# Rescheduling the per-head q/k/v convolution, Silu and L2-norm work across the ACT, DVE and PE streams of the pipelined gated-delta-net loop

A Trainium2 kernel in raw Bass, reviewed for correctness before it was run.

## The reference

~~~python
import math
import jax, jax.numpy as jnp
from jax import lax
import numpy as np
D_MODEL = 1024
BATCH = 1
SEQ = 512
DEPTH = 2
N_MIXERS = 2
N_GDN_LAYERS = (DEPTH + 1) // 2
N_DIFF_LAYERS = DEPTH // 2
GDN_HEADS = 8
GDN_DK = 128
GDN_DV = 128
GDN_QK = GDN_HEADS * GDN_DK
GDN_V = GDN_HEADS * GDN_DV
GDN_CONV = 4
GDN_CHUNK = 64
GDN_IN = 2 * GDN_QK + 2 * GDN_V + 2 * GDN_HEADS
DIFF_HEADS = 8
DIFF_HD = D_MODEL // (2 * DIFF_HEADS)
DIFF_IN = 3 * D_MODEL
DIFF_Q_BLOCK = 128
ROPE_THETA = 10000.0
FFN_HIDDEN = 2816
FFN_CONV = 3
DEEPNORM_ALPHA = (2.0 * DEPTH) ** 0.25
DEEPNORM_BETA = (8.0 * DEPTH) ** -0.25
LN_EPS = 1e-5
RMS_EPS = 1e-6
kernel_name = "hybrid_gdn_diffattn_convffn_deepnorm"
def layer_norm(x, g, b):
    xf = x.astype(jnp.float32)
    mu = jnp.mean(xf, -1, keepdims=True)
    var = jnp.mean(jnp.square(xf - mu), -1, keepdims=True)
    return ((xf - mu) * lax.rsqrt(var + LN_EPS)).astype(x.dtype) * g + b
def rms_norm(x, w):
    xf = x.astype(jnp.float32)
    return (xf * lax.rsqrt(jnp.mean(xf * xf, -1, keepdims=True) + RMS_EPS)).astype(x.dtype) * w
def l2_norm(x):
    xf = x.astype(jnp.float32)
    return xf * lax.rsqrt(jnp.sum(xf * xf, -1, keepdims=True) + RMS_EPS)
def causal_dwconv(x, w):
    K = w.shape[0]
    T = x.shape[1]
    xp = jnp.pad(x, ((0, 0), (K - 1, 0), (0, 0)))
    y = xp[:, K - 1:K - 1 + T] * w[K - 1]
    for j in range(K - 1):
        y = y + xp[:, j:j + T] * w[j]
    return y
def rope_tables(positions, head_dim):
    inv_freq = ROPE_THETA ** (-jnp.arange(0, head_dim, 2, dtype=jnp.float32) / head_dim)
    ang = positions.astype(jnp.float32)[..., None] * inv_freq
    return jnp.cos(ang)[:, :, None, None, :], jnp.sin(ang)[:, :, None, None, :]
def apply_rope(x, cos, sin):
    xf = x.astype(jnp.float32)
    x1, x2 = jnp.split(xf, 2, -1)
    return jnp.concatenate([x1 * cos - x2 * sin, x2 * cos + x1 * sin], -1).astype(x.dtype)
def gated_delta_rule_chunked(q, k, v, g, beta):
    f32 = jnp.float32
    B, T, H, dk = q.shape
    dv = v.shape[-1]
    C = GDN_CHUNK
    N = T // C
    def to_chunks(t):
        t = t.astype(f32).reshape((B, N, C, H) + t.shape[3:])
        return jnp.moveaxis(t, (1, 3), (0, 2))
    q = to_chunks(q) * (dk ** -0.5)
    k = to_chunks(k)
    v = to_chunks(v)
    beta = to_chunks(beta)
    gc = jnp.cumsum(to_chunks(g), axis=-1)
    causal = jnp.tril(jnp.ones((C, C), bool))
    strict = jnp.tril(jnp.ones((C, C), bool), -1)
    decay = jnp.exp(jnp.where(causal, gc[..., :, None] - gc[..., None, :], -jnp.inf))
    kb = k * beta[..., None]
    low = jnp.where(strict, jnp.einsum('nbhid,nbhjd->nbhij', kb, k) * decay, 0.0)
    a_mat = low + jnp.eye(C, dtype=f32)
    rhs = jnp.concatenate([v * beta[..., None], kb * jnp.exp(gc)[..., None]], -1)
    sol = lax.linalg.triangular_solve(a_mat, rhs, left_side=True, lower=True, unit_diagonal=True)
    u, w = sol[..., :dv], sol[..., dv:]
    attn_intra = jnp.where(causal, jnp.einsum('nbhid,nbhjd->nbhij', q, k) * decay, 0.0)
    q_dec = q * jnp.exp(gc)[..., None]
    g_last = gc[..., -1]
    k_dec = k * jnp.exp(g_last[..., None] - gc)[..., None]
    def step(S, xs):
        q_i, k_i, u_i, w_i, a_i, gl = xs
        v_new = u_i - jnp.einsum('bhcd,bhde->bhce', w_i, S)
        o = jnp.einsum('bhcd,bhde->bhce', q_i, S) + jnp.einsum('bhij,bhje->bhie', a_i, v_new)
        S = S * jnp.exp(gl)[..., None, None] + jnp.einsum('bhcd,bhce->bhde', k_i, v_new)
        return S, o
    S0 = jnp.zeros((B, H, dk, dv), f32)
    _, o = lax.scan(step, S0, (q_dec, k_dec, u, w, attn_intra, g_last))
    return jnp.moveaxis(o, (0, 2), (1, 3)).reshape(B, T, H, dv)
def gated_deltanet(x, w_in, conv_w, a_log, dt_bias, norm_w, w_out):
    B, T, _ = x.shape
    h = x @ w_in
    s0 = 2 * GDN_QK + GDN_V
    qkv, gate, a, b = jnp.split(h, [s0, s0 + GDN_V, s0 + GDN_V + GDN_HEADS], axis=-1)
    qkv = jax.nn.silu(causal_dwconv(qkv, conv_w))
    q, k, v = jnp.split(qkv, [GDN_QK, 2 * GDN_QK], axis=-1)
    q = l2_norm(q.reshape(B, T, GDN_HEADS, GDN_DK))
    k = l2_norm(k.reshape(B, T, GDN_HEADS, GDN_DK))
    v = v.reshape(B, T, GDN_HEADS, GDN_DV)
    beta = jax.nn.sigmoid(b.astype(jnp.float32))
    g = -jnp.exp(a_log.astype(jnp.float32)) * jax.nn.softplus(a.astype(jnp.float32) + dt_bias.astype(jnp.float32))
    o = gated_delta_rule_chunked(q, k, v, g, beta).astype(x.dtype)
    o = rms_norm(o, norm_w) * jax.nn.silu(gate.reshape(B, T, GDN_HEADS, GDN_DV))
    return o.reshape(B, T, GDN_V) @ w_out
def diff_attention(x, cos, sin, w_in, lam_q1, lam_k1, lam_q2, lam_k2, subln_w, w_out, lambda_init):
    B, T, _ = x.shape
    q, k, v = jnp.split(x @ w_in, 3, axis=-1)
    q = apply_rope(q.reshape(B, T, DIFF_HEADS, 2, DIFF_HD), cos, sin)
    k = apply_rope(k.reshape(B, T, DIFF_HEADS, 2, DIFF_HD), cos, sin)
    v = v.reshape(B, T, DIFF_HEADS, 2 * DIFF_HD)
    f32 = jnp.float32
    lam = (jnp.exp(jnp.sum(lam_q1.astype(f32) * lam_k1.astype(f32)))
           - jnp.exp(jnp.sum(lam_q2.astype(f32) * lam_k2.astype(f32))) + lambda_init)
    nb = T // DIFF_Q_BLOCK
    q_blocks = jnp.moveaxis(q.reshape(B, nb, DIFF_Q_BLOCK, DIFF_HEADS, 2, DIFF_HD), 1, 0)
    kpos = jnp.arange(T)
    scale = DIFF_HD ** -0.5
    def block(args):
        q_blk, i = args
        s = jnp.einsum('bqhcd,bkhcd->bhcqk', q_blk, k, preferred_element_type=f32) * scale
        qpos = i * DIFF_Q_BLOCK + jnp.arange(DIFF_Q_BLOCK)
        s = jnp.where(kpos[None, :] <= qpos[:, None], s, -jnp.inf)
        p = jax.nn.softmax(s, axis=-1)
        p = p[:, :, 0] - lam * p[:, :, 1]
        return jnp.einsum('bhqk,bkhe->bqhe', p.astype(v.dtype), v)
    o = lax.map(block, (q_blocks, jnp.arange(nb)))
    o = jnp.moveaxis(o, 0, 1).reshape(B, T, DIFF_HEADS, 2 * DIFF_HD)
    o = rms_norm(o, subln_w) * (1.0 - lambda_init)
    return o.reshape(B, T, D_MODEL) @ w_out
def conv_ffn(x, w_up, conv_w, conv_b, w_down):
    h = causal_dwconv(x @ w_up, conv_w) + conv_b
    a, b = jnp.split(h, 2, axis=-1)
    return (jax.nn.silu(a) * b) @ w_down
def setup_inputs(seed: int = 0) -> dict:
    key = jax.random.key(seed)
    ks = jax.random.split(key, 24)
    f32 = jnp.float32
    nrm = lambda k, shape, s: jax.random.normal(k, shape, f32) * s
    x = jax.random.normal(ks[0], (BATCH, SEQ, D_MODEL), f32)
    offset = jax.random.randint(ks[1], (BATCH, 1), 0, 4096, dtype=jnp.int32)
    positions = offset + jnp.arange(SEQ, dtype=jnp.int32)[None, :]
    ng, nd = N_GDN_LAYERS, N_DIFF_LAYERS
    conv_ch = 2 * GDN_QK + GDN_V
    dt = jnp.exp(jax.random.uniform(ks[2], (ng, GDN_HEADS), f32, math.log(1e-3), math.log(1e-1)))
    return {
        "x": x,
        "positions": positions,
        "gdn_w_in": nrm(ks[3], (ng, D_MODEL, GDN_IN), D_MODEL ** -0.5),
        "gdn_conv_w": nrm(ks[4], (ng, GDN_CONV, conv_ch), GDN_CONV ** -0.5),
        "gdn_a_log": jnp.log(jax.random.uniform(ks[5], (ng, GDN_HEADS), f32, 1.0, 16.0)),
        "gdn_dt_bias": dt + jnp.log(-jnp.expm1(-dt)),
        "gdn_norm_w": 1.0 + nrm(ks[6], (ng, GDN_DV), 0.02),
        "gdn_w_out": nrm(ks[7], (ng, GDN_V, D_MODEL), GDN_V ** -0.5 * DEEPNORM_BETA),
        "diff_w_in": nrm(ks[8], (nd, D_MODEL, DIFF_IN), D_MODEL ** -0.5),
        "diff_lam_q1": nrm(ks[9], (nd, DIFF_HD), 0.1),
        "diff_lam_k1": nrm(ks[10], (nd, DIFF_HD), 0.1),
        "diff_lam_q2": nrm(ks[11], (nd, DIFF_HD), 0.1),
        "diff_lam_k2": nrm(ks[12], (nd, DIFF_HD), 0.1),
        "diff_subln_w": 1.0 + nrm(ks[13], (nd, 2 * DIFF_HD), 0.02),
        "diff_w_out": nrm(ks[14], (nd, D_MODEL, D_MODEL), D_MODEL ** -0.5 * DEEPNORM_BETA),
        "ffn_w_up": nrm(ks[15], (DEPTH, D_MODEL, 2 * FFN_HIDDEN), D_MODEL ** -0.5),
        "ffn_conv_w": nrm(ks[16], (DEPTH, FFN_CONV, 2 * FFN_HIDDEN), FFN_CONV ** -0.5),
        "ffn_conv_b": nrm(ks[17], (DEPTH, 2 * FFN_HIDDEN), 0.01),
        "ffn_w_down": nrm(ks[18], (DEPTH, FFN_HIDDEN, D_MODEL), FFN_HIDDEN ** -0.5 * DEEPNORM_BETA),
        "ln_mix_g": 1.0 + nrm(ks[19], (DEPTH, D_MODEL), 0.02),
        "ln_mix_b": nrm(ks[20], (DEPTH, D_MODEL), 0.01),
        "ln_ffn_g": 1.0 + nrm(ks[21], (DEPTH, D_MODEL), 0.02),
        "ln_ffn_b": nrm(ks[22], (DEPTH, D_MODEL), 0.01),
    }
def reference(x, positions, gdn_w_in, gdn_conv_w, gdn_a_log, gdn_dt_bias, gdn_norm_w, gdn_w_out,
              diff_w_in, diff_lam_q1, diff_lam_k1, diff_lam_q2, diff_lam_k2, diff_subln_w, diff_w_out,
              ffn_w_up, ffn_conv_w, ffn_conv_b, ffn_w_down, ln_mix_g, ln_mix_b, ln_ffn_g, ln_ffn_b):
    cos, sin = rope_tables(positions, DIFF_HD)
    for i in range(DEPTH):
        j = i // N_MIXERS
        if i % N_MIXERS == 0:
            m = gated_deltanet(x, gdn_w_in[j], gdn_conv_w[j], gdn_a_log[j], gdn_dt_bias[j],
                               gdn_norm_w[j], gdn_w_out[j])
        else:
            lambda_init = 0.8 - 0.6 * math.exp(-0.3 * i)
            m = diff_attention(x, cos, sin, diff_w_in[j], diff_lam_q1[j], diff_lam_k1[j],
                               diff_lam_q2[j], diff_lam_k2[j], diff_subln_w[j], diff_w_out[j],
                               lambda_init)
        x = layer_norm(DEEPNORM_ALPHA * x + m, ln_mix_g[i], ln_mix_b[i])
        f = conv_ffn(x, ffn_w_up[i], ffn_conv_w[i], ffn_conv_b[i], ffn_w_down[i])
        x = layer_norm(DEEPNORM_ALPHA * x + f, ln_ffn_g[i], ln_ffn_b[i])
    return x
_drawn_inputs = setup_inputs
def setup_inputs(seed=0):
    import zlib
    import numpy as np
    out = dict(_drawn_inputs(seed))
    spreads = {}
    factors = {'gdn_norm_w': 24.165,
     'diff_lam_q1': 34.724,
     'diff_lam_k1': 50.096,
     'diff_lam_k2': 33.04,
     'diff_subln_w': 24.876,
     'ffn_conv_b': 8.0,
     'ln_mix_b': 3.1,
     'ln_ffn_b': 3.054,
     'diff_lam_q2': 8.0}
    for name, (base, spread) in spreads.items():
        noise = np.random.default_rng([zlib.crc32(name.encode()), seed]).standard_normal(out[name].shape)
        drawn = base * np.exp(spread * noise) if base else spread * noise
        out[name] = __import__('jax').numpy.asarray(drawn.astype(out[name].dtype))
    for name, factor in factors.items():
        out[name] = (out[name] * factor).astype(out[name].dtype)
    return out
~~~

## The kernel before

This version passed the check below.

Parts that the change does not touch are left out, as marked.

~~~python
from contextlib import ExitStack
import math
import numpy as np
import concourse.bass as bass
from concourse import mybir
F32 = mybir.dt.float32
F32R = mybir.dt.float32r
I32 = mybir.dt.int32
ALU = mybir.AluOpType
ACT = mybir.ActivationFunctionType
AX = mybir.AxisListType
ds = bass.ds
P = 128
T = 512
NT = T // P
D = 1024
KT = D // P
HEADS = 8
PAIRS = HEADS // 2
HD = 64
FFN = 2816
JT = FFN // P
DEPTH = 2
ALPHA = (2.0 * DEPTH) ** 0.25
LN_EPS = 1e-5
RMS_EPS = 1e-6
F32_MAX = float(np.finfo(np.float32).max)
ROOT_MAX = 1.8446e19
SMALL = 2.0 ** -8
LAM_INIT = 0.8 - 0.6 * math.exp(-0.3)
SLOT = 1024
RAW = 4
LEVELS = [2, 4, 8, 16, 32, 64]
DOWN_PARTS = [(0, 8), (8, 8), (16, 6)]
C_GDN_IN = 0
C_GDN_OUT = C_GDN_IN + 4 * HEADS
C_UP = [C_GDN_OUT + KT, 0]
C_DOWN = [C_UP[0] + 2 * JT, 0]
C_V = C_DOWN[0] + KT * len(DOWN_PARTS)
C_QK = C_V + 8
C_ATT_OUT = C_QK + 2 * HEADS
C_UP[1] = C_ATT_OUT + KT
C_DOWN[1] = C_UP[1] + 2 * JT
CHUNKS = C_DOWN[1] + KT * len(DOWN_PARTS)
T_GDN_IN = 0
T_GDN_OUT = T_GDN_IN + 4 * HEADS
T_UP = [T_GDN_OUT + KT, 0]
T_DOWN = [T_UP[0] + 2 * JT, 0]
T_QK = T_DOWN[0] + KT
T_ATT_OUT = T_QK + 2 * HEADS
T_UP[1] = T_ATT_OUT + KT
T_DOWN[1] = T_UP[1] + 2 * JT
T_OUT = [T_GDN_OUT, T_DOWN[0], T_ATT_OUT, T_DOWN[1]]
BOTH = (0, 1)
def numbered(keys):
    return {k: i + 1 for i, k in enumerate(keys)}, len(keys)
LV = [f"{k}{s}" for s in LEVELS for k in ("P", "T", "TT") if (k, s) != ("T", LEVELS[-1])]
PE_AT, PE_N = numbered(["er", "d", "dT", "kk", "qk", "kt", "lt", "vt"] + LV
                       + ["v0", "w", "S0", "v1", "S1", "v2", "S2", "v3", "o", "ms"])
DVE_AT, DVE_N = numbered(["L", "T0a", "T0", "A", "Rw", "kd", "Rv"] + LV + ["S0", "S1", "S2", "o1", "og", "hi", "lo"])
ACT_AT, ACT_N = numbered(["er", "DD", "DT", "LT", "v0", "w", "v1", "v2", "v3", "sq", "ln", "rms"])
POOL_AT, POOL_N = numbered(["GU", "GL", "MB", "mD", "mDT", "qd", "TTa", "TT"])
ORDER = (3, 0, 1, 2)
IA, IA_N = numbered(["q tap", "q silu", "q sq", "k tap", "k silu", "k sq", "q ln", "q exp", "k ln", "k exp",
                     "v tap", "v silu"])
ID, ID_N = numbered(["q1", "q2", "k1", "k2", "q norm", "k norm", "v1", "v2"])
TWO_PI = 2.0 * math.pi
def two_pi_parts():
    rest, parts = TWO_PI, []
    for bits in (7, 15, 23):
        step = 2.0 ** (2 - bits)
        part = math.floor(rest / step) * step
        parts.append(part)
        rest -= part
    return parts + [float(np.float32(rest))]
ROUND = 1.5 * 2.0 ** 23
def build(nc, a):
    ctx = ExitStack()
    with ctx:
        def sb(name, shape, dt=F32):
            return ctx.enter_context(nc.sbuf_tensor(name, shape, dt))
        def sem(name):
            return ctx.enter_context(nc.semaphore(name))
# ... lines 84 to 92 left out
        u_lo = sb("u_lo", [P, JT, T], F32R)
        scr = sb("scr", [P, 2, T])
        vec = sb("vec", [P, 5, P])
        cos = sb("cos", [P, T])
# ... lines 97 to 141 left out
        GL, GU, MB, ER, DT, DD, LT, TM, TT, RW, RV, QD = (pair(n, i) for i, n in enumerate(
            ["GL", "GU", "MB", "ER", "DT", "DD", "LT", "TM", "TT", "RW", "RV", "QD"]))
        PB, WN, KD, AT, LM = GL, GU, MB, DT, DD
        S_V = pair("SV", 12, (P, 2, P))
# ... lines 146 to 160 left out
        bank = [ctx.enter_context(nc.psum_tensor(f"bank{i}", [P, T], F32)) for i in range(8)]
# ... lines 162 to 186 left out
        def fcb(l, t):
            return vec[:, 3, ds(l * 2 * JT + t, 1)]
        def gcw(j, t):
            return vec[:, 4, ds(j * 24 + t, 1)]
        def ln_g(i, m):
# ... lines 192 to 203 left out
        def tile_of(w, col):
            return w[:, ds(col, P)].rearrange("(k p) n -> p k n", p=P)
        def split_hi(act, base, it, r):
            act.wait_ge(raw_loaded[r % RAW], 16 * (base // RAW + it + r // RAW + 1))
            if not (isinstance(it, int) and base + RAW * it + r < 2):
                act.wait_ge(chunk_done, base + RAW * it + r - 1)
            nc.scalar.activation(w_hi[:, r % 2, :], raw[:, r % RAW, :], ACT.Copy).then_inc(hi_ready, 1)
        def split_lo(dve, base, it, r):
            dve.wait_ge(hi_ready, base + RAW * it + r + 1)
            nc.vector.tensor_tensor(w_lo[:, r % 2, :], raw[:, r % RAW, :], w_hi[:, r % 2, :].bitcast(F32),
# ... lines 214 to 225 left out
        def _(sp):
            def load(base, it, r, src, first=False):
# ... lines 228 to 230 left out
                dst = raw[:, r % RAW, 0:nk * nn].rearrange("p (k n) -> p k n", k=nk)
                sp.dma_start(dst, src).then_inc(raw_loaded[r % RAW], 16)
            def load_gdn(it, r, first=False):
                tile = ORDER[r % RAW] * HEADS + r // RAW
# ... lines 235 to 275 left out
        def _(pool):
            n = [0]
            def param(dst, src):
                nc.gpsimd.dma_start(dst, src).then_inc(params_loaded, 16)
                n[0] += 1
            param(w_ab[:, :, :], w_gdn[:, 4 * D:4 * D + 2 * HEADS].rearrange("(k p) n -> p k n", p=P))
# ... lines 282 to 343 left out
            with pool.Fori(0, PAIRS) as it:
                for e in BOTH:
# ... lines 346 to 357 left out
                    nc.gpsimd.tensor_tensor(DT[e][:, :, :], DT[e][:, :, :], rep(upto[:, :]),
                                            ALU.mult).then_inc(d_pool, 1)
                    pool.wait_ge(in_dve, 1 + ID_N * h + ID["q norm"])
                    nc.gpsimd.tensor_tensor(QD[e][:, :, :], qT[e][:, :].rearrange("p (n t) -> p n t", n=NT),
                                            ER[e][:, :, :], ALU.mult).then_inc(d_pool, 1)
# ... lines 363 to 387 left out
            def ln_start(i):
                if i in (0, 2):
                    pool.wait_ge(chunk_done, C_GDN_OUT if i == 0 else C_ATT_OUT)
                else:
                    pool.wait_ge(chunk_done, C_DOWN[i // 2])
# ... lines 393 to 404 left out
        def _(act):
            act.wait_ge(eps_ready, 1)
            for m in range(KT):
                act.wait_ge(turned, m + 1)
                nc.scalar.activation(xT[:, m, :], bank[m % 2][:, :], ACT.Copy).then_inc(x_hi_ready, 1)
                act.wait_ge(x_hi_ready, 2 * m + 1)
                nc.scalar.activation(x_hi[:, m, :], xT[:, m, :], ACT.Copy).then_inc(x_hi_ready, 1)
            for r in range(2):
                split_hi(act, 0, 0, r)
            act.wait_ge(masks_ready, N_MASKS)
            act.wait_ge(params_loaded, 16 * N_PARAMS)
            z, b_in = ab[:, 1, :, 0:HEADS], ab[:, 0, :, HEADS:]
            act.wait_ge(ab_dve, 3)
            nc.scalar.activation(z, z, ACT.Exp, scale=-1.0).then_inc(ab_act, 1)
            nc.scalar.activation(ab[:, 1, :, HEADS:], b_in, ACT.Exp, scale=-1.0).then_inc(ab_act, 1)
            act.wait_ge(ab_act, 1)
            nc.scalar.activation(z, z, ACT.Ln, bias=ones[:, 0:1]).then_inc(ab_act, 1)
            nc.scalar.activation(heads_row[:, 0, :], heads_row[:, 0, :], ACT.Exp).then_inc(ab_act, 1)
            act.wait_ge(ab_psum, 6)
            nc.scalar.activation(bege[:, :, :], bank[2][:, 64:96].rearrange("p (n h) -> p n h", n=NT),
                                 ACT.Exp).then_inc(ab_act, 1)
            nc.scalar.activation(kdecs[:, :, :], bank[2][:, 96:128].rearrange("p (n h) -> p n h", n=NT),
                                 ACT.Exp).then_inc(ab_act, 1)
            act.wait_ge(lam_dve, 2)
            nc.scalar.activation(small[:, 2:4], small[:, 0:2], ACT.Exp).then_inc(lam_act, 1)
            for i, t in enumerate((sin, cos)):
                act.wait_ge(rope_dve, 2 + 8 * (i + 1))
                nc.scalar.activation(t[:, :], t[:, :], ACT.Sin).then_inc(rope_act, 1)
            def tap(h, e, r):
                i = r - 1
                name, acc = "qkv"[i], scr[:, r % 2, :]
                act.wait_ge(chunk_done, 4 * h + r + 1)
                act.wait_ge(in_act, 1 + IA_N * h + (IA["q silu"] if name == "v" else 0))
                nc.scalar.activation(acc, bank[r % 2][:, :], ACT.Copy, scale=gcw(3, i * 8 + h)).then_inc(in_act, 1)
                wait_read(act, r, 2 * h + r // 2)
                dst = (qT, kT, vT)[i][e]
                nc.scalar.activation(dst[:, :], acc, ACT.Silu).then_inc(in_act, 1)
                if name != "v":
                    act.wait_ge(in_act, 1 + IA_N * h + IA[name + " silu"])
                    nc.scalar.activation(sq_qk[i][:, :], dst[:, :], ACT.Square).then_inc(in_act, 1)
            def norms(h, e):
                for i, name in enumerate("qk"):
                    act.wait_ge(in_sums, 2 * h + i + 1)
                    nc.scalar.activation(sq_qk[i][:, :], X(e, i)[:, :], ACT.Ln, bias=bias_rms).then_inc(in_act, 1)
                    act.wait_ge(in_act, 1 + IA_N * h + IA[name + " ln"])
                    nc.scalar.activation(sq_qk[i][:, :], sq_qk[i][:, :], ACT.Exp, scale=-0.5).then_inc(in_act, 1)
            def gate(h, e):
                act.wait_ge(chunk_done, 4 * h + 1)
                nc.scalar.activation(gT[e][:, :], bank[0][:, :], ACT.Silu).then_inc(bank_read[0], 1)
            def step(h, e, more):
                def v3(b):
                    return b[:, :].rearrange("p (n t) -> p n t", n=NT)
                def pe(name):
                    act.wait_ge(d_pe, 1 + h * PE_N + PE_AT[name])
                for src, i, dst in (("er", 2, ER), ("d", 0, DD), ("dT", 1, DT)):
                    pe(src)
                    nc.scalar.activation(dst[e][:, :, :], v3(X(e, i)), ACT.Exp).then_inc(d_act, 1)
                split_hi(act, C_GDN_IN, h, 5)
                tap(h, e, 3)
                pe("lt")
                nc.scalar.activation(LT[e][:, :, :], v3(X(e, 0)), ACT.Copy).then_inc(d_act, 1)
                if more:
                    split_hi(act, C_GDN_IN, h, 6)
                    gate(h + 1, 1 - e)
                    split_hi(act, C_GDN_IN, h, 7)
                    tap(h + 1, 1 - e, 1)
                    split_hi(act, C_GDN_IN, h, 8)
                    tap(h + 1, 1 - e, 2)
                pe("v0")
                nc.scalar.activation(S_V[e][:, 1, :], X(e, 1)[:, 0:P], ACT.Copy).then_inc(d_act, 1)
                pe("w")
                nc.scalar.activation(WN[e][:, :, :], v3(X(e, 0)), ACT.Copy, scale=-1.0).then_inc(d_act, 1)
                for n in range(1, NT):
                    pe(f"v{n}")
                    nc.scalar.activation(S_V[e][:, 1, :], X(e, 1)[:, n * P:(n + 1) * P], ACT.Copy).then_inc(d_act, 1)
                pe("o")
                nc.scalar.activation(PB[e][:, :, :].rearrange("p n t -> p (n t)"), X(e, 2)[:, :],
                                     ACT.Square).then_inc(d_act, 1)
                if more:
                    norms(h + 1, 1 - e)
                rms = LT[e][:, :, :].rearrange("p n t -> p (n t)")
                pe("ms")
                nc.scalar.activation(rms, X(e, 0)[:, :], ACT.Ln, bias=bias_rms).then_inc(d_act, 1)
                act.wait_ge(d_act, 1 + h * ACT_N + ACT_AT["ln"])
                nc.scalar.activation(rms, rms, ACT.Exp, scale=-0.5).then_inc(d_act, 1)
            split_hi(act, C_GDN_IN, 0, 2)
            gate(0, 0)
            split_hi(act, C_GDN_IN, 0, 3)
            tap(0, 0, 1)
            split_hi(act, C_GDN_IN, 0, 4)
            tap(0, 0, 2)
            norms(0, 0)
            with act.Fori(0, PAIRS - 1) as it:
                for e in BOTH:
                    step(2 * it + e, e, True)
            step(HEADS - 2, 0, True)
            step(HEADS - 1, 1, False)
            def out_tiles(i, base, parts):
                n = len(parts)
                last = base + KT * n == CHUNKS
                def body(it):
                    for r in range(4 * n):
                        if not (last and isinstance(it, int) and it == 1 and r + 2 >= 4 * n):
                            split_hi(act, base, n * it, r + 2)
                        if r % n == n - 1:
                            m = r // n
                            wait_read(act, m, T_OUT[i] // 2 + 2 * it + m // 2)
                            act.wait_ge(ln_summed, 18 * i + 8 * it + 2 * m + 1)
                            nc.scalar.activation(sq_ln[:, m % 2, :],
                                                 yT[:, ds(4 * it + m, 1), :].rearrange("p a t -> p (a t)"),
                                                 ACT.Square).then_inc(sq_ready, 1)
                if last:
                    body(0)
                    body(1)
                else:
                    with act.Fori(0, 2) as it:
                        body(it)
            def norm(i):
                act.wait_ge(ln_psum, 2 * i + 1)
                nc.scalar.activation(scr[:, 0, :], bank[2][:, :], ACT.Copy).then_inc(ln_act, 1)
                nc.scalar.activation(scr[:, 1, :], bank[2][:, :], ACT.Square).then_inc(ln_act, 1)
                act.wait_ge(ln_dve, LN_DVE * i + 2)
                nc.scalar.activation(scr[:, 1, :], scr[:, 1, :], ACT.Sqrt, bias=bias_ln).then_inc(ln_act, 1)
                for m in range(KT):
                    act.wait_ge(ln_dve, LN_DVE * i + 8 + m)
                    nc.scalar.activation(xT[:, m, :], yT[:, m, :], ACT.Identity, bias=ln_b(i, m),
                                         scale=ln_g(i, m)).then_inc(x_hi_ready, 1)
                    act.wait_ge(x_hi_ready, 2 * KT * (i + 1) + 2 * m + 1)
                    nc.scalar.activation(x_hi[:, m, :], xT[:, m, :], ACT.Copy).then_inc(x_hi_ready, 1)
            def ffn(l):
                with act.Fori(0, JT // 2) as it:
                    for r in range(4):
# ... lines 537 to 542 left out
                        nc.scalar.activation(acc, bank[r % 2][:, :], ACT.Identity, bias=fcb(l, t),
                                             scale=fcw(l, 2, t)).then_inc(f_act, 1)
                        if gate:
                            wait_read(act, 0, T_UP[l] // 2 + 2 * it + s)
                            nc.scalar.activation(acc, acc, ACT.Silu).then_inc(f_act, 1)
                        else:
                            act.wait_ge(f_dve, 1 + 4 * p + 3)
                            nc.scalar.activation(u_hi[:, ds(2 * it + s, 1), :].rearrange("p a t -> p (a t)"), acc,
                                                 ACT.Copy).then_inc(f_act, 1)
            out_tiles(0, C_GDN_OUT, [0])
            norm(0)
# ... lines 554 to 556 left out
            with act.Fori(0, 2) as it:
# ... lines 558 to 560 left out
                for tb in range(NT):
                    nc.scalar.activation(v_tok[:, tb, ds(it * T, T)], bank[2 + tb][:, :], ACT.Copy).then_inc(v_out, 1)
            with act.Fori(0, PAIRS) as it:
                for e in BOTH:
                    h = 2 * it + e
                    for kind in range(2):
# ... lines 567 to 569 left out
                        nc.scalar.activation(qk_raw[kind][:, :], bank[r % 2][:, :], ACT.Copy,
                                             scale=(HD ** -0.5 if kind == 0 else 1.0)).then_inc(bank_read[kind], 1)
                    for qb in range(NT):
                        W = (qb + 1) * P
# ... lines 574 to 578 left out
                        act.wait_ge(t_pe, 1 + h * TP_N + TP["turn", qb])
                        nc.scalar.activation(PTs[qb % 2][:, 0:W], bank[2][:, 0:W], ACT.Copy).then_inc(t_act, 1)
                    act.wait_ge(t_dve, 1 + h * TD_N + TD["oc"])
                    nc.scalar.activation(att_sq[:, :], att_o[:, :], ACT.Square).then_inc(t_act, 1)
                    act.wait_ge(t_pe, 1 + h * TP_N + TP["ms"])
                    nc.scalar.activation(att_std[:, :], bank[2][:, :], ACT.Sqrt, bias=bias_rms_small,
                                         scale=SMALL * SMALL).then_inc(t_act, 1)
                    act.wait_ge(t_dve, 1 + h * TD_N + TD["o"])
                    nc.scalar.activation(u_hi[:, ds(h, 1), :].rearrange("p a t -> p (a t)"), att_o[:, :],
                                         ACT.Copy).then_inc(t_act, 1)
            out_tiles(2, C_ATT_OUT, [0])
            norm(2)
# ... lines 591 to 594 left out
        def _(dve):
# ... lines 596 to 598 left out
            for i, s in enumerate([*bank_read, in_act, in_dve, d_pe, d_dve, d_act, d_pool, f_act, f_dve, v_out,
                                   t_pe, t_dve, t_act]):
                nc.vector.memset(scr[:, 0, i:i + 1], 0.0).then_inc(s, D_DVE0 if s is d_dve else 1)
            nc.vector.memset(eps[:, 1:2], LN_EPS).then_inc(eps_ready, 1)
            for m in range(KT):
# ... lines 604 to 649 left out
            for t, shift in ((sin, 0.0), (cos, 0.25)):
# ... lines 651 to 664 left out
                k += 8
            def tap(h, r, j):
                i, acc, sh = r - 1, scr[:, r % 2, :], j + 1
                name = "qkv"[i]
                if j == 0:
                    dve.wait_ge(in_act, 1 + IA_N * h + IA[name + " tap"])
                else:
                    dve.wait_ge(in_dve, 1 + ID_N * h + ID[f"{name}{j}"])
                ins = nc.vector.scalar_tensor_tensor(acc[:, sh:T], bank[r % 2][:, 0:T - sh], gcw(3 - sh, i * 8 + h),
                                                     acc[:, sh:T], ALU.mult, ALU.add)
                ins.then_inc(in_dve if j < 2 else bank_read[r % 2], 1)
            def norms(h, e):
                for i, name in enumerate("qk"):
                    dve.wait_ge(in_act, 1 + IA_N * h + IA[name + " exp"])
                    x = (qT, kT)[i][e]
                    nc.vector.scalar_tensor_tensor(x[:, :], sq_qk[i][:, :], P ** -0.5 if i == 0 else 1.0, x[:, :],
                                                   ALU.mult, ALU.mult).then_inc(in_dve, 1)
            def step(h, e, more):
# ... lines 683 to 689 left out
                    return b[:, :].rearrange("p (n t) -> p n t", n=NT)
                def rep(mask):
                    return mask.unsqueeze(1).to_broadcast([P, NT, P])
                def bc(t):
                    return t[:, :, ds(h, 1)].to_broadcast([P, NT, P])
                def masked(i):
                    pe(f"P{LEVELS[i]}")
                    nc.vector.tensor_tensor(PB[e][:, :, :], v3(X(e, 0)), rep(level[:, i + 1, :]),
                                            ALU.mult).then_inc(d_dve, 1)
                def added(i):
                    if i < len(LEVELS) - 1:
                        pe(f"T{LEVELS[i]}")
                        nc.vector.tensor_tensor(TM[e][:, :, :], v3(X(e, 1)), TM[e][:, :, :], ALU.add).then_inc(d_dve, 1)
                    pe(f"TT{LEVELS[i]}")
                    nc.vector.tensor_tensor(TT[e][:, :, :], v3(X(e, 2)), TT[e][:, :, :], ALU.add).then_inc(d_dve, 1)
                for j in range(3):
                    tap(h, 3, j)
                split_lo(dve, C_GDN_IN, h, 5)
                pe("kk")
                pool("mD")
                nc.vector.tensor_tensor(LM[e][:, :, :], v3(X(e, 0)), DD[e][:, :, :], ALU.mult).then_inc(d_dve, 1)
                own("L")
                nc.vector.tensor_tensor(TM[e][:, :, :], LM[e][:, :, :], rep(level[:, 0, :]), ALU.mult).then_inc(d_dve, 1)
                own("T0a")
                nc.vector.tensor_tensor(TM[e][:, :, :], TM[e][:, :, :], rep(ident[:, :]), ALU.add).then_inc(d_dve, 1)
                pe("qk")
                pool("mDT")
                nc.vector.tensor_tensor(AT[e][:, :, :], v3(X(e, 1)), DT[e][:, :, :], ALU.mult).then_inc(d_dve, 1)
                pe("kt")
                nc.vector.tensor_tensor(RW[e][:, :, :], v3(X(e, 2)), bc(bege), ALU.mult).then_inc(d_dve, 1)
                nc.vector.tensor_tensor(KD[e][:, :, :], v3(X(e, 2)), bc(kdecs), ALU.mult).then_inc(d_dve, 1)
                pe("vt")
                nc.vector.tensor_tensor(RV[e][:, :, :], v3(X(e, 1)), bc(beta), ALU.mult).then_inc(d_dve, 1)
                if more:
                    split_lo(dve, C_GDN_IN, h, 6)
                masked(0)
                added(0)
                if more:
                    split_lo(dve, C_GDN_IN, h, 7)
                masked(1)
                if more:
                    tap(h + 1, 1, 0)
                added(1)
                if more:
                    tap(h + 1, 1, 1)
                masked(2)
                if more:
                    tap(h + 1, 1, 2)
                added(2)
                masked(3)
                added(3)
                masked(4)
                added(4)
                if more:
                    split_lo(dve, C_GDN_IN, h, 8)
                masked(5)
                if more:
                    tap(h + 1, 2, 0)
                added(5)
                if more:
                    tap(h + 1, 2, 1)
                    tap(h + 1, 2, 2)
                for n in range(NT - 1):
                    pe(f"S{n}")
                    S, new = S_V[e][:, 0, :], X(e, 0)[:, n * P:(n + 1) * P]
                    if n == 0:
                        nc.vector.tensor_copy(S, new).then_inc(d_dve, 1)
                    else:
                        own(f"S{n - 1}")
                        nc.vector.scalar_tensor_tensor(S, S, ER[e][:, n, P - 1:P], new, ALU.mult,
                                                       ALU.add).then_inc(d_dve, 1)
                if more:
                    norms(h + 1, 1 - e)
                out, slot = TM[e][:, :, :].rearrange("p n t -> p (n t)"), ds(h, 1)
                u = u_hi[:, slot, :].rearrange("p a t -> p (a t)")
                dve.wait_ge(d_act, 1 + h * ACT_N + ACT_AT["rms"])
                nc.vector.tensor_tensor(TM[e][:, :, :], v3(X(e, 2)), LT[e][:, :, :], ALU.mult).then_inc(d_dve, 1)
                own("o1")
                nc.vector.scalar_tensor_tensor(out, out, gdn_nw, gT[e][:, :], ALU.mult, ALU.mult).then_inc(d_dve, 1)
                own("og")
                nc.vector.tensor_copy(u, out).then_inc(d_dve, 1)
                own("hi")
                nc.vector.tensor_tensor(u_lo[:, slot, :].rearrange("p a t -> p (a t)"), out, u.bitcast(F32),
                                        ALU.subtract).then_inc(d_dve, 1)
            split_lo(dve, C_GDN_IN, 0, 2)
            split_lo(dve, C_GDN_IN, 0, 3)
            for j in range(3):
                tap(0, 1, j)
            split_lo(dve, C_GDN_IN, 0, 4)
            for j in range(3):
                tap(0, 2, j)
            norms(0, 0)
            with dve.Fori(0, PAIRS - 1) as it:
                for e in BOTH:
                    step(2 * it + e, e, True)
            step(HEADS - 2, 0, True)
            step(HEADS - 1, 1, False)
            def out_tiles(i, base, parts):
                n = len(parts)
                last = base + KT * n == CHUNKS
                def body(it):
                    for r in range(4 * n):
                        if not (last and isinstance(it, int) and it == 1 and r + 2 >= 4 * n):
                            split_lo(dve, base, n * it, r + 2)
                        if r % n == n - 1:
                            m = r // n
                            dve.wait_ge(chunk_done, base + 4 * n * it + r + 1)
# ... lines 797 to 801 left out
                if last:
                    body(0)
                    body(1)
                else:
                    with dve.Fori(0, 2) as it:
                        body(it)
            def norm(i):
                n0 = LN_DVE * i
                dve.wait_ge(ln_psum, 2 * i + 2)
                dve.wait_ge(ln_act, 3 * i + 2)
                nc.vector.tensor_tensor(scr[:, 1, :], bank[3][:, :], scr[:, 1, :], ALU.subtract).then_inc(ln_dve, 1)
                dve.wait_ge(ln_dve, n0 + 1)
                nc.vector.tensor_scalar(scr[:, 1, :], scr[:, 1, :], 0.0, None, ALU.max).then_inc(ln_dve, 1)
                for m in range(KT // 2):
                    nc.vector.tensor_tensor(yT[:, m, :], yT[:, m, :], scr[:, 0, :], ALU.subtract).then_inc(ln_dve, 1)
                dve.wait_ge(ln_act, 3 * i + 3)
                nc.vector.reciprocal(scr[:, 1, :], scr[:, 1, :]).then_inc(ln_dve, 1)
                dve.wait_ge(ln_dve, n0 + 7)
                def lo(m):
# ... lines 821 to 823 left out
                for m in range(KT):
                    if m >= KT // 2:
                        dve.wait_ge(ln_pool, KT // 2 * i + m - KT // 2 + 1)
                    nc.vector.tensor_tensor(yT[:, m, :], yT[:, m, :], scr[:, 1, :], ALU.mult).then_inc(ln_dve, 1)
                    if m >= 2:
                        lo(m - 2)
                lo(KT - 2)
                lo(KT - 1)
            def ffn(l):
                with dve.Fori(0, JT // 2) as it:
                    for r in range(4):
# ... lines 835 to 839 left out
                        n0 = 4 * p + (0 if gate else 1)
                        dve.wait_ge(f_act, 1 + 4 * p + (1 if gate else 3))
                        nc.vector.scalar_tensor_tensor(acc[:, 1:T], bank[r % 2][:, 0:T - 1], fcw(l, 1, t),
                                                       acc[:, 1:T], ALU.mult, ALU.add).then_inc(f_dve, 1)
                        dve.wait_ge(f_dve, 1 + n0 + 1)
                        nc.vector.scalar_tensor_tensor(acc[:, 2:T], bank[r % 2][:, 0:T - 2], fcw(l, 0, t),
                                                       acc[:, 2:T], ALU.mult,
                                                       ALU.add).then_inc(bank_read[r % 2], 1)
                        if not gate:
                            wait_read(dve, 1, T_UP[l] // 2 + 2 * it + s)
                            nc.vector.tensor_tensor(acc, acc_a[:, s, :], acc, ALU.mult).then_inc(f_dve, 1)
                            dve.wait_ge(f_act, 1 + 4 * p + 4)
                            slot = ds(2 * it + s, 1)
# ... lines 853 to 865 left out
            with dve.Fori(0, PAIRS) as it:
                for e in BOTH:
                    h = 2 * it + e
                    def own(*key):
                        dve.wait_ge(t_dve, 1 + h * TD_N + TD[key if len(key) > 1 else key[0]])
                    for kind in range(2):
                        split_lo(dve, C_QK, it, 2 * e + kind + 2)
# ... lines 873 to 887 left out
                    for qb in range(NT):
                        W = (qb + 1) * P
                        col = att_col[:, qb % 2]
                        for c in range(2):
                            dve.wait_ge(t_pe, 1 + h * TP_N + TP["sc", qb, c])
                            nc.vector.tensor_reduce(col[:, 0, c:c + 1], bank[4 + 2 * (qb % 2) + c][:, 0:W], AX.X,
                                                    ALU.max, negate=True).then_inc(t_dve, 1)
                        dve.wait_ge(t_act, 1 + h * TA_N + TA["exp", qb, 1])
                        nc.vector.reciprocal(col[:, 2, :], col[:, 1, :]).then_inc(t_dve, 1)
                        own("rec", qb)
# ... lines 898 to 933 left out
        def _(pe):
# ... lines 935 to 966 left out
            def project(h, p0, p1):
                for p in range(p0, p1):
# ... lines 969 to 977 left out
                    if k == KT - 1:
                        ins.then_inc(chunk_done, 1)
            def square_sum(h, e, i):
                pe.wait_ge(in_act, 1 + IA_N * h + IA["qk"[i] + " sq"])
                nc.tensor.matmul(X(e, i)[:, :], ones[:, :], sq_qk[i][:, :], start=True, stop=True).then_inc(in_sums, 1)
            def step(h, e, more):
                def dve(name):
# ... lines 985 to 1008 left out
                pool("GL")
                pe.wait_ge(in_act, 1 + IA_N * h + IA["q ln"])
                nc.tensor.matmul(X(e, 0)[:, :], upto[:, :], GL[e][:, :, :].rearrange("p n t -> p (n t)"),
                                 start=True, stop=True).then_inc(d_pe, 1)
                pe.wait_ge(in_act, 1 + IA_N * h + IA["k ln"])
                four(1, at(GL), lambda n: upto[:, :])
                fill(2, 5)
                act("DD")
                pe.wait_ge(in_dve, 1 + ID_N * h + ID["k norm"])
                four(0, cols(kT), cols(kT))
                act("DT")
# ... lines 1020 to 1026 left out
                dve("A")
                pe.wait_ge(in_act, 1 + IA_N * h + IA["v silu"])
                four(1, cols(vT), None, turn=True)
                fill(11, 13)
                p = 13
                for i, s in enumerate(LEVELS):
# ... lines 1033 to 1041 left out
                    if i == 0:
                        pool("TT")
                        dve("Rv")
                    else:
                        dve(f"TT{LEVELS[i - 1]}")
                    if s != LEVELS[-1]:
                        four(1, at(TT), at(PB))
                    four(2, at(PB), at(TT))
                    if more and s == LEVELS[3]:
                        square_sum(h + 1, 1 - e, 0)
                dve(f"TT{LEVELS[-1]}")
                S, V = S_V[e][:, 0, :], S_V[e][:, 1, :]
                for n in range(NT):
# ... lines 1055 to 1060 left out
                    if n == 0:
                        four(0, at(RW), at(TT))
                        act("w")
                        pool("qd")
                    else:
                        fill(p, p + 1)
                        p += 1
                        nc.tensor.matmul(X(e, 2)[:, c], S, QD[e][:, n, :], start=True, stop=False)
                    act(f"v{n}")
                    if n < NT - 1:
                        nc.tensor.matmul(X(e, 0)[:, c], KD[e][:, n, :], V, start=True, stop=True)
                    nc.tensor.matmul(X(e, 2)[:, c], V, AT[e][:, n, :], start=(n == 0), stop=True).then_inc(d_pe, 1)
                    if n < NT - 1:
                        fill(p, p + 1)
                        p += 1
                if more:
                    assert p == 4 * KT
                    square_sum(h + 1, 1 - e, 1)
                act("sq")
                nc.tensor.matmul(X(e, 0)[:, :], mean_h[:, :], PB[e][:, :, :].rearrange("p n t -> p (n t)"),
                                 start=True, stop=True).then_inc(d_pe, 1)
            project(0, 0, 3 * KT)
            square_sum(0, 0, 0)
            project(0, 3 * KT, 4 * KT)
            square_sum(0, 0, 1)
            with pe.Fori(0, PAIRS - 1) as it:
                for e in BOTH:
                    step(2 * it + e, e, True)
            step(HEADS - 2, 0, True)
            step(HEADS - 1, 1, False)
            def out_tiles(i, base, t0, parts, total):
                n = len(parts)
                with pe.Fori(0, 2) as it:
# ... lines 1094 to 1130 left out
            with pe.Fori(0, PAIRS) as it:
                for e in BOTH:
                    h = 2 * it + e
                    def dve(*key):
                        pe.wait_ge(t_dve, 1 + h * TD_N + TD[key if len(key) > 1 else key[0]])
                    def act(*key):
                        pe.wait_ge(t_act, 1 + h * TA_N + TA[key if len(key) > 1 else key[0]])
                    for kind in range(2):
                        r = 2 * e + kind
# ... lines 1140 to 1145 left out
                    def scores(qb):
                        W = (qb + 1) * P
# ... lines 1148 to 1190 left out
TA, TA_N = numbered([k for qb in range(NT) for k in (("exp", qb, 0), ("exp", qb, 1), ("PT", qb))]
                    + ["sq", "std", "hi"])
TD, TD_N = numbered([("rope1", 0), ("rope2", 0), ("qz", 0), ("qz", 1), ("rope1", 1), ("rope2", 1), "kr"]
# ... lines 1194 to 1196 left out
TP, TP_N = numbered([("rot", 0), ("rot", 1), ("sc", 0, 0), ("sc", 0, 1)]
# ... lines 1198 to 1201 left out
VEC_ROWS = [122, 120, 88, 88, 96]
N_PARAMS = 1 + DEPTH * 8 + 2 + 4 + 2 + 1 + 1 + 4
N_MASKS = 2 + 1 + 2 + 2 + 2 + 1 + 3 * 7 + 2 + 2 + 3
AB_DVE = 9
LN_DVE = 2 + KT // 2 + 1 + KT
ROPE_DVE = 18
LAM_DVE = 5
INPUTS = ["x", "positions", "gdn_w_in", "gdn_conv_w", "gdn_a_log", "gdn_dt_bias", "gdn_norm_w", "gdn_w_out",
          "diff_w_in", "diff_lam_q1", "diff_lam_k1", "diff_lam_q2", "diff_lam_k2", "diff_subln_w", "diff_w_out",
          "ffn_w_up", "ffn_conv_w", "ffn_conv_b", "ffn_w_down", "ln_mix_g", "ln_mix_b", "ln_ffn_g", "ln_ffn_b"]
def kernel(**inputs):
# ... lines 1213 to 1217 left out
    arrays["inv_freq"] = np.ascontiguousarray(np.tile(freq, 4)[:, None])
    aps = {n: nc.dram_tensor(f"in_{n}", v.shape, mybir.dt.from_np(v.dtype), kind="ExternalInput").ap()
           for n, v in arrays.items()}
    aps["out"] = nc.dram_tensor("out_x", (1, T, D), F32, kind="ExternalOutput").ap()
# ... lines 1222 to 1225 left out
~~~

## The change

The change regroups ScalarE work in the delta-net head loop so that activations using the same function run closer together and ACT stops stalling on VectorE. The v convolution of the next head, with the weight split next to it, moves to the end of the current step, and only its Silu stays at the start of the next one. The k Silu, the two norm logarithms and the k sum of squares move into the state recurrence, and the norm exponentials sit beside the output RMS exponential. The `IA` and `ID` tables are renumbered to match the new program order.

~~~diff
--- before.py
+++ after.py
@@ -60,11 +60,11 @@
 DVE_AT, DVE_N = numbered(["L", "T0a", "T0", "A", "Rw", "kd", "Rv"] + LV + ["S0", "S1", "S2", "o1", "og", "hi", "lo"])
 ACT_AT, ACT_N = numbered(["er", "DD", "DT", "LT", "v0", "w", "v1", "v2", "v3", "sq", "ln", "rms"])
 POOL_AT, POOL_N = numbered(["GU", "GL", "MB", "mD", "mDT", "qd", "TTa", "TT"])
 ORDER = (3, 0, 1, 2)
-IA, IA_N = numbered(["q tap", "q silu", "q sq", "k tap", "k silu", "k sq", "q ln", "q exp", "k ln", "k exp",
-                     "v tap", "v silu"])
-ID, ID_N = numbered(["q1", "q2", "k1", "k2", "q norm", "k norm", "v1", "v2"])
+IA, IA_N = numbered(["q tap", "q silu", "q sq", "k tap", "k silu", "k sq", "q ln", "k ln", "v tap",
+                     "q exp", "k exp", "v silu"])
+ID, ID_N = numbered(["q1", "q2", "k1", "k2", "v1", "v2", "q norm", "k norm"])
 TWO_PI = 2.0 * math.pi
 def two_pi_parts():
     rest, parts = TWO_PI, []
     for bits in (7, 15, 23):
@@ -429,26 +429,26 @@
             nc.scalar.activation(small[:, 2:4], small[:, 0:2], ACT.Exp).then_inc(lam_act, 1)
             for i, t in enumerate((sin, cos)):
                 act.wait_ge(rope_dve, 2 + 8 * (i + 1))
                 nc.scalar.activation(t[:, :], t[:, :], ACT.Sin).then_inc(rope_act, 1)
-            def tap(h, e, r):
-                i = r - 1
-                name, acc = "qkv"[i], scr[:, r % 2, :]
+            def tap(h, r):
                 act.wait_ge(chunk_done, 4 * h + r + 1)
-                act.wait_ge(in_act, 1 + IA_N * h + (IA["q silu"] if name == "v" else 0))
-                nc.scalar.activation(acc, bank[r % 2][:, :], ACT.Copy, scale=gcw(3, i * 8 + h)).then_inc(in_act, 1)
+                act.wait_ge(in_act, 1 + IA_N * h + (IA["q silu"] if r == 3 else 0))
+                nc.scalar.activation(scr[:, r % 2, :], bank[r % 2][:, :], ACT.Copy,
+                                     scale=gcw(3, (r - 1) * 8 + h)).then_inc(in_act, 1)
+            def silu(h, e, r):
+                dst = (qT, kT, vT)[r - 1][e]
                 wait_read(act, r, 2 * h + r // 2)
-                dst = (qT, kT, vT)[i][e]
-                nc.scalar.activation(dst[:, :], acc, ACT.Silu).then_inc(in_act, 1)
-                if name != "v":
-                    act.wait_ge(in_act, 1 + IA_N * h + IA[name + " silu"])
-                    nc.scalar.activation(sq_qk[i][:, :], dst[:, :], ACT.Square).then_inc(in_act, 1)
-            def norms(h, e):
-                for i, name in enumerate("qk"):
-                    act.wait_ge(in_sums, 2 * h + i + 1)
-                    nc.scalar.activation(sq_qk[i][:, :], X(e, i)[:, :], ACT.Ln, bias=bias_rms).then_inc(in_act, 1)
-                    act.wait_ge(in_act, 1 + IA_N * h + IA[name + " ln"])
-                    nc.scalar.activation(sq_qk[i][:, :], sq_qk[i][:, :], ACT.Exp, scale=-0.5).then_inc(in_act, 1)
+                nc.scalar.activation(dst[:, :], scr[:, r % 2, :], ACT.Silu).then_inc(in_act, 1)
+                if r < 3:
+                    act.wait_ge(in_act, 1 + IA_N * h + IA["qk"[r - 1] + " silu"])
+                    nc.scalar.activation(sq_qk[r - 1][:, :], dst[:, :], ACT.Square).then_inc(in_act, 1)
+            def norm_ln(h, e, i):
+                act.wait_ge(in_sums, 2 * h + i + 1)
+                nc.scalar.activation(sq_qk[i][:, :], X(e, i)[:, :], ACT.Ln, bias=bias_rms).then_inc(in_act, 1)
+            def norm_exp(h, i):
+                act.wait_ge(in_act, 1 + IA_N * h + IA["qk"[i] + " ln"])
+                nc.scalar.activation(sq_qk[i][:, :], sq_qk[i][:, :], ACT.Exp, scale=-0.5).then_inc(in_act, 1)
             def gate(h, e):
                 act.wait_ge(chunk_done, 4 * h + 1)
                 nc.scalar.activation(gT[e][:, :], bank[0][:, :], ACT.Silu).then_inc(bank_read[0], 1)
             def step(h, e, more):
@@ -458,43 +458,58 @@
                     act.wait_ge(d_pe, 1 + h * PE_N + PE_AT[name])
                 for src, i, dst in (("er", 2, ER), ("d", 0, DD), ("dT", 1, DT)):
                     pe(src)
                     nc.scalar.activation(dst[e][:, :, :], v3(X(e, i)), ACT.Exp).then_inc(d_act, 1)
-                split_hi(act, C_GDN_IN, h, 5)
-                tap(h, e, 3)
+                silu(h, e, 3)
                 pe("lt")
                 nc.scalar.activation(LT[e][:, :, :], v3(X(e, 0)), ACT.Copy).then_inc(d_act, 1)
                 if more:
                     split_hi(act, C_GDN_IN, h, 6)
                     gate(h + 1, 1 - e)
                     split_hi(act, C_GDN_IN, h, 7)
-                    tap(h + 1, 1 - e, 1)
+                    tap(h + 1, 1)
+                    silu(h + 1, 1 - e, 1)
                     split_hi(act, C_GDN_IN, h, 8)
-                    tap(h + 1, 1 - e, 2)
+                    tap(h + 1, 2)
                 pe("v0")
                 nc.scalar.activation(S_V[e][:, 1, :], X(e, 1)[:, 0:P], ACT.Copy).then_inc(d_act, 1)
                 pe("w")
                 nc.scalar.activation(WN[e][:, :, :], v3(X(e, 0)), ACT.Copy, scale=-1.0).then_inc(d_act, 1)
+                if more:
+                    silu(h + 1, 1 - e, 2)
                 for n in range(1, NT):
                     pe(f"v{n}")
                     nc.scalar.activation(S_V[e][:, 1, :], X(e, 1)[:, n * P:(n + 1) * P], ACT.Copy).then_inc(d_act, 1)
+                    if more and n < 3:
+                        norm_ln(h + 1, 1 - e, n - 1)
                 pe("o")
                 nc.scalar.activation(PB[e][:, :, :].rearrange("p n t -> p (n t)"), X(e, 2)[:, :],
                                      ACT.Square).then_inc(d_act, 1)
                 if more:
-                    norms(h + 1, 1 - e)
+                    split_hi(act, C_GDN_IN, h, 9)
+                    tap(h + 1, 3)
                 rms = LT[e][:, :, :].rearrange("p n t -> p (n t)")
                 pe("ms")
                 nc.scalar.activation(rms, X(e, 0)[:, :], ACT.Ln, bias=bias_rms).then_inc(d_act, 1)
+                if more:
+                    norm_exp(h + 1, 0)
+                    norm_exp(h + 1, 1)
                 act.wait_ge(d_act, 1 + h * ACT_N + ACT_AT["ln"])
                 nc.scalar.activation(rms, rms, ACT.Exp, scale=-0.5).then_inc(d_act, 1)
             split_hi(act, C_GDN_IN, 0, 2)
             gate(0, 0)
             split_hi(act, C_GDN_IN, 0, 3)
-            tap(0, 0, 1)
+            tap(0, 1)
+            silu(0, 0, 1)
             split_hi(act, C_GDN_IN, 0, 4)
-            tap(0, 0, 2)
-            norms(0, 0)
+            tap(0, 2)
+            silu(0, 0, 2)
+            norm_ln(0, 0, 0)
+            norm_ln(0, 0, 1)
+            split_hi(act, C_GDN_IN, 0, 5)
+            tap(0, 3)
+            norm_exp(0, 0)
+            norm_exp(0, 1)
             with act.Fori(0, PAIRS - 1) as it:
                 for e in BOTH:
                     step(2 * it + e, e, True)
             step(HEADS - 2, 0, True)
@@ -701,11 +716,8 @@
                         pe(f"T{LEVELS[i]}")
                         nc.vector.tensor_tensor(TM[e][:, :, :], v3(X(e, 1)), TM[e][:, :, :], ALU.add).then_inc(d_dve, 1)
                     pe(f"TT{LEVELS[i]}")
                     nc.vector.tensor_tensor(TT[e][:, :, :], v3(X(e, 2)), TT[e][:, :, :], ALU.add).then_inc(d_dve, 1)
-                for j in range(3):
-                    tap(h, 3, j)
-                split_lo(dve, C_GDN_IN, h, 5)
                 pe("kk")
                 pool("mD")
                 nc.vector.tensor_tensor(LM[e][:, :, :], v3(X(e, 0)), DD[e][:, :, :], ALU.mult).then_inc(d_dve, 1)
                 own("L")
@@ -742,14 +754,12 @@
                 added(4)
                 if more:
                     split_lo(dve, C_GDN_IN, h, 8)
                 masked(5)
-                if more:
-                    tap(h + 1, 2, 0)
                 added(5)
                 if more:
-                    tap(h + 1, 2, 1)
-                    tap(h + 1, 2, 2)
+                    for j in range(3):
+                        tap(h + 1, 2, j)
                 for n in range(NT - 1):
                     pe(f"S{n}")
                     S, new = S_V[e][:, 0, :], X(e, 0)[:, n * P:(n + 1) * P]
                     if n == 0:
@@ -758,8 +768,11 @@
                         own(f"S{n - 1}")
                         nc.vector.scalar_tensor_tensor(S, S, ER[e][:, n, P - 1:P], new, ALU.mult,
                                                        ALU.add).then_inc(d_dve, 1)
                 if more:
+                    split_lo(dve, C_GDN_IN, h, 9)
+                    for j in range(3):
+                        tap(h + 1, 3, j)
                     norms(h + 1, 1 - e)
                 out, slot = TM[e][:, :, :].rearrange("p n t -> p (n t)"), ds(h, 1)
                 u = u_hi[:, slot, :].rearrange("p a t -> p (a t)")
                 dve.wait_ge(d_act, 1 + h * ACT_N + ACT_AT["rms"])
@@ -777,8 +790,11 @@
                 tap(0, 1, j)
             split_lo(dve, C_GDN_IN, 0, 4)
             for j in range(3):
                 tap(0, 2, j)
+            split_lo(dve, C_GDN_IN, 0, 5)
+            for j in range(3):
+                tap(0, 3, j)
             norms(0, 0)
             with dve.Fori(0, PAIRS - 1) as it:
                 for e in BOTH:
                     step(2 * it + e, e, True)
@@ -1072,11 +1088,11 @@
                     nc.tensor.matmul(X(e, 2)[:, c], V, AT[e][:, n, :], start=(n == 0), stop=True).then_inc(d_pe, 1)
                     if n < NT - 1:
                         fill(p, p + 1)
                         p += 1
-                if more:
-                    assert p == 4 * KT
-                    square_sum(h + 1, 1 - e, 1)
+                    if more and n == 1:
+                        square_sum(h + 1, 1 - e, 1)
+                assert p == 4 * KT
                 act("sq")
                 nc.tensor.matmul(X(e, 0)[:, :], mean_h[:, :], PB[e][:, :, :].rearrange("p n t -> p (n t)"),
                                  start=True, stop=True).then_inc(d_pe, 1)
             project(0, 0, 3 * KT)
~~~

## The check

The check is the build for the chip, then a run in the instruction-level simulator with its race detector on. The run must end, and the outputs must be finite and agree with the reference within bounds. The ways it can end:

A. it passes
B. a data race: two accesses to the same memory (SBUF, PSUM or DRAM) that nothing orders, a PSUM bank conflict among them
C. a semaphore race: a wait that different increments can meet, or an increment or clear that is not ordered with a wait and can change what the wait sees
D. deadlock or hang: instructions wait on each other for ever, whether the build finds the cycle, the simulator stops, or the run times out
E. NaN or inf turns up in an output or on the way
F. wrong values: finite, but they differ from the reference by more than the check allows
G. a read of memory that was never written or still holds another tile's data, or an access out of bounds
H. the build refuses the kernel: no space, an operand or instruction that the hardware rules do not allow, or a check of the builder such as low-precision accumulation
I. the chip stops the program with an error

## The review, before the run

**Semaphore numbering.**
- ACT issues, per head: q tap, q silu, q sq, k tap, k silu, k sq, q ln, k ln, v tap, q exp, k exp, and v silu at the start of the next step. This is the new `IA` list, and the prologue gives the same order.
- DVE issues q1 q2 k1 k2 v1 v2, q norm, k norm, which is the new `ID` list.
- The totals stay 12 and 8. Waits elsewhere go by name. "k norm" still follows "q norm", so it covers "q norm" for PE.

**scr slot 1 (q, then v, then the next q).**
- The v tap waits for `IA["q silu"]` of its own head.
- v silu waits through `wait_read(act, r, 2 * h + r // 2)` for the third DVE tap.
- The next q tap waits for `1 + IA_N * h`, the whole previous head, whose last entry is now "v silu". The longer life of v in slot 1 is therefore covered.
- Slot 0 (k) is covered by the same full-head wait.

**Weight splits.**
- `split_hi(h, 9)` is chunk 4h+9, the old `split_hi(h+1, 5)`. It uses the same raw slot 1, load count h+3, and w_hi slot 1.
- Its wait `chunk_done >= 4h+8` frees chunk 4h+7.
- The prologue adds chunk 5 and steps 0..6 give 9, 13, ..., 33. All eight old calls are present in sequence, and `out_tiles` continues at 34.
- DVE keeps the same order for `split_lo`.

**PSUM.**
- `square_sum(h + 1, 1 - e, 1)` at n == 1 writes X(1-e,1), last used by step h-1. It waits for "k sq", which ACT issues after its v3 copy of that step.
- `norm_ln` waits for `in_sums`, q before k. PE reuses X(e,0) and X(e,1) in the next step only after "q ln" and "k ln".
- The v tap on bank 1 follows `chunk_done >= 4(h+1)+4`. DVE reads bank 1 only after "v tap". PE's next bank-1 tile needs `bank_read[1]`.

**sq_qk.** The next head's Square follows a Silu that waits for DVE taps. In DVE order those taps come after the previous `norms`. That closes write-after-read for both q and k.

**Place of least trust: orderings the old code got for free.**
- Formerly ACT's v silu in step h waited for a DVE tap issued inside step h, hence after DVE's `gT` read in step h-1. That DVE tap now precedes the read, so the edge is gone.
- `gate(h + 1, 1 - e)` overwrites that same `gT[1-e]`.
- ACT still passes `pe("lt")` before the gate. The lt result lands in X(e,0), which held the kk product that DVE reads to form "L". It must follow DVE's "L" of step h, which is after "og" of step h-1, so the order survives. The exact PE lines are not shown, but lt cannot be formed without L.
- DVE no longer waits for "v tap" at step start. Its first op waits for `pe("kk")` and `pool("mD")`, and kk itself follows `act("DD")`.

**Deadlock.**
- ACT: v0, w, then k silu, which needs the k taps that DVE runs after `added(5)`. Those taps need "k tap", which ACT issues before v0.
- PE at n == 1 needs "k sq", which ACT issues before it waits for v1. The k ln follows v2, which PE issues after the square sum.
- At the tail, `split_hi(h, 9)` needs its raw load and fills already complete by "o", and PE's ms needs only "sq", issued before it. DVE's norms wait for exponentials that follow ms, and ms needs nothing from DVE after S2.
- Prologue: k ln waits for PE's v projection, whose weights were split earlier. No cycle appears.

**Build.** `assert p == 4 * KT` now runs for the last step too. The visible `p += 1` lines are unconditional. The level-loop increments are not shown but are probably unconditional as well, because `fill` is called even when `more` is false.

**Numerics.** The operations, scales and operands are unchanged and only their order moved. No new uninitialised read or out-of-range index was found.

Chances: A 90%, B 4%, C 1%, D 2%, E 0.5%, F 1%, G 0.5%, H 1%, I 0%.

Forecast: A

## The result

The version passed the check.

## Why

The change moves work inside three in-order streams. It holds because the counters were renumbered to match, and because each ordering that a buffer still needs survives by another path, as far as the visible code and the race detector show.

**Counters.** ACT now issues q tap, q silu, q sq, k tap, k silu, k sq, q ln, k ln, v tap, q exp, k exp, and v silu one step later. That is the new `IA` list, entry for entry.
- DVE issues q1, q2, k1, k2, v1, v2, q norm, k norm, which is the new `ID` list. The totals stay 12 and 8, so `1 + IA_N * h` and `1 + ID_N * h` still mark whole heads.
- With the old `ID`, "v1" would be 7. The second v tap of head 0 would wait for `in_dve` at 8 when only 6 can have arrived (the initial 1, q1, q2, k1, k2, v1). The missing increments are `norms(0, 0)`, behind that wait in the same queue: a deadlock (not run).
- With the old `IA`, "q exp" would be 8, which the k logarithm now reaches, so that wait alone would no longer cover q's exponential. In the visible code DVE's v taps would still cover it, because they precede the norms and would wait for 11, the old "v tap" and now the place of "k exp" (not run).

**`scr` slot 1.** The v partial sum now lives from the end of step h into step h+1.
- The v tap waits for its own head's "q silu".
- The next q tap waits for `1 + IA_N * h`, and the last entry of a head is still "v silu".
- Had "v silu" run after the next q tap, slot 1 would have been overwritten or the wait would never be met.

**`gT`.** ACT's v silu used to wait for a DVE tap issued after DVE's read of `gT` in the step before. That tap now precedes the read.
- ACT still passes `pe("lt")` before `gate(h + 1, 1 - e)`.
- The lt result is read from `X(e, 0)`, where DVE read the kk product to form "L". DVE issues "L" of step h after "og" of step h-1.
- The PE line that waits for DVE before lt is left out above. The race detector's silence agrees with this path.

**Recurrence.** On PE, `square_sum(h + 1, 1 - e, 1)` follows the n == 1 matmuls and waits for "k sq". ACT issues "k sq" after `w` and before it waits for v1.
- The k logarithm follows v2, which PE reaches after that sum.
- The v taps on DVE stand after the S0 to S2 updates. Placed before them, DVE would wait for "v tap", which ACT issues after `pe("o")`. The last "o" uses the state that S2 has yet to write, so the three would wait in a ring (not run).

**Tail.** `split_hi(act, C_GDN_IN, h, 9)` is chunk 4h+9 and waits for `chunk_done` at 4h+8. The last fill stands in the n == 3 trip, before the "o" matmul. ACT has already issued "sq", which is all the visible code makes PE wait for before ms.
- The prologue splits chunk 5, and steps 0 to 6 split 9, 13, up to 33. `out_tiles` then starts at 34.

**`sq_qk`.** The Square for the next head follows a silu that needs DVE's later taps. Those taps wait for an `in_dve` count beyond the previous head's norms.

**Assert.** `assert p == 4 * KT` now also runs in the last step. The build passed, so `p` ends at 32 on both paths.

The run does not show whether the new order is faster. The bodies of `wait_read` and `fill`, and some PE waits, are left out above.

## On a chip

The pass leaves open the speed on a chip and the accuracy of Exp, Ln and Silu there. The Trainium skill's page on ScalarE activation LUTs says these are piecewise cubics that are not fp32-exact, with Exp measured up to 165 ULP off. Nothing shown compares that with the check's bounds.

## The review in hindsight

The review forecast A and was right. The deciding step was the search under "orderings the old code got for free". It saw that the moved v taps removed an edge which had protected `gT`, then found the replacement through `pe("lt")` and "L", and said that the PE lines behind it were not visible.

It matched both tables against the issue order, but did not say why the `ID` match is critical. Working out the old `ID` numbers would have shown a DVE self-deadlock at the second v tap.

Its doubt about the moved assert was fair, since the level loop's increments are left out. The passing build closed it.

On `sq_qk` it relied on DVE order alone. A stronger line was printed: `dve.wait_ge(in_dve, 1 + ID_N * h + ID[f"{name}{j}"])` puts the later taps explicitly behind the previous norms.

## What to carry to other kernels

When instructions move within a stream that signals through a counted semaphore, rewrite the issue order of each engine and compare it entry by entry with the numbering table. Then list every wait that moved, and ask which unrelated buffers it also protected. For each one, find another chain of waits that still covers the reuse. For work moved to the tail of a step, check that what it waits for needs nothing queued behind it.
